# A change to a kernel

A Trainium2 kernel in raw Bass. Each change is traced through the code before it is run; then its result is given, and at the end why.

## The inputs

From the reference program:

~~~python
D_MODEL = 2048
BATCH = 1
SEQ = 256
DEPTH = 1
GLA_HEADS = 4
GLA_DK = D_MODEL // 16
GLA_DV = D_MODEL // 8
GLA_GATE_RANK = 16
GLA_GATE_TAU = 16.0
GLA_CHUNK = 64
CONV_WIDTH = 4
NSA_HEADS = 8
NSA_KV_HEADS = 2
NSA_GROUP = NSA_HEADS // NSA_KV_HEADS
NSA_HEAD_DIM = 128
CMP_BLOCK = 32
CMP_STRIDE = 16
CMP_HIDDEN = 128
SEL_BLOCK = 64
SEL_TOPK = 16
WINDOW = 512
Q_BLOCK = 128
D_FF = -(-8 * D_MODEL // (3 * 256)) * 256
EPS = 1e-6
NEG = -1e30
GLA_QK = GLA_HEADS * GLA_DK
GLA_VW = GLA_HEADS * GLA_DV
GLA_QKV = 2 * GLA_QK + GLA_VW
NSA_QW = NSA_HEADS * NSA_HEAD_DIM
NSA_KVW = NSA_KV_HEADS * NSA_HEAD_DIM
MIX_WIDTH = GLA_VW + NSA_QW
PROJ_SIZES = (GLA_QKV, GLA_GATE_RANK, GLA_VW, NSA_QW, NSA_KVW, NSA_KVW, NSA_KVW, NSA_KVW, NSA_KVW, NSA_KVW, 3 * NSA_HEADS)
PROJ_WIDTH = sum(PROJ_SIZES)
DEPTH_2 = 2
GRID_W = 64
CTX_LEN = 256
HEAD_DIM = 128
HALF_DIM = HEAD_DIM // 2
AXIS_FREQS = HEAD_DIM // 4
ROPE_THETA = 10000.0
N_HEADS_A = 8
N_KV_A = 2
N_HEADS_B = 8
N_KV_B = 2
def setup_inputs(seed=0):
    out = dict(first_inputs(seed))
    for name, value in second_inputs(seed + 1).items():
        if name != "x":
            out[name + "_2"] = value
    return out
def setup_inputs(seed=0):
    import zlib
    import numpy as np
    out = dict(_drawn_inputs(seed))
    spreads = {}
    factors = {'attn_norm_g': 4.352,
     'gla_gate_w2': 3.897,
     'gla_gate_b': 64.0,
     'gla_norm_g': 6.178,
     'nsa_q_norm_g': 8.0,
     'nsa_kc_norm_g': 46.251,
     'nsa_ks_norm_g': 8.0,
     'nsa_kw_norm_g': 8.0,
     'cmp_k_pos': 8.0,
     'ffn_norm_g': 10.877,
     'ev_pre_g_2': 3.793,
     'ev_post_g_2': 200.0,
     'ev_q_norm_2': 28.233,
     'ev_k_norm_2': 25.368,
     'ev_sink_2': 8.0,
     'od_mod_b_2': 9.674,
     'od_pre_g_2': 142.291,
     'od_post_g_2': 200.0,
     'cmp_v_pos': 8.0,
     'ev_mod_b_2': 4.012,
     'od_pool_scale_2': 22.47}
    for name, (base, spread) in spreads.items():
        noise = np.random.default_rng([zlib.crc32(name.encode()), seed]).standard_normal(out[name].shape)
        drawn = base * np.exp(spread * noise) if base else spread * noise
        out[name] = __import__('jax').numpy.asarray(drawn.astype(out[name].dtype))
    for name, factor in factors.items():
        out[name] = (out[name] * factor).astype(out[name].dtype)
    return out
~~~

## The kernel

This version passes the check below. Parts that the changes do not touch are left out, as marked.

~~~python
from contextlib import ExitStack
import numpy as np
import concourse.bass as bass
from concourse import mybir
F32 = mybir.dt.float32
F32R = mybir.dt.float32r
ACT = mybir.ActivationFunctionType
ALU = mybir.AluOpType
AX = mybir.AxisListType
P = 128
T = 256
TT = T // P
D = 2048
DT = D // P
EPS = 1e-6
NEG = -1e30
HALF = 8 * P
DH = 128
GLA_H, GLA_DV = 4, 256
CHUNK, TAU = 64, 16.0
# ... lines 21 to 23 left out
CHUNKS = (16, 16, 12)
# ... lines 25 to 28 left out
GATE_ROW = 32
STAGES = [("last", 1), ("conv", 16), ("gout", 8), ("nkv", 12), ("nq", 8), ("outg", 8), ("outn", 8),
# ... lines 31 to 33 left out
FIRST, COUNT = {}, {}
# ... lines 35 to 80 left out
SUMS_OF = {"down0": "up0", "up1": "down0", "down1": "up1", "up2": "down1", "up2b": "up2", "down2": "up2b",
# ... lines 82 to 119 left out
def steps(eng, stage, body, first=0, last=0, splits=(), between=None):
    n = COUNT[stage]
    for k in range(first):
        body(0, k)
    cuts = [first] + [k for k in splits if first < k < n - last] + [n - last]
    for k0, k1 in zip(cuts, cuts[1:]):
        if between is not None and k0 > first:
# ... lines 127 to 134 left out
    for k in range(n - last, n):
# ... lines 136 to 171 left out
def half_width(i, s, c):
    short = c == 1 and FIRST["down2"] <= s < FIRST["down2"] + COUNT["down2"]
    return (CHUNKS[2] - 8) * P if short and isinstance(i, int) else HALF
def build(nc, x, ctx_in, w_main, w_side, cols_in, cons_in, gla_masks_in, counts_in, gate_w2_in, cmp_w2_in, out):
    stack = ExitStack()
    with stack:
# ... lines 178 to 186 left out
        RAW, HI, LO, SIDE, RES, B, A, PR, CO = (0, 16 * K, 32 * K, 48 * K, 64 * K, 80 * K, 112 * K, 144 * K, 189 * K)
        raw = at("raw", RAW, [P, 4, HALF])
        w_hi = at("w_hi", HI, [P, 4, HALF], F32R)
        w_lo = at("w_lo", LO, [P, 4, HALF], F32R)
# ... lines 191 to 309 left out
        ps = stack.enter_context(nc.psum_tensor("ps", [P, 8, 512], F32))
# ... lines 311 to 325 left out
        hi_ready = S("hi_ready")
        lo_ready = S("lo_ready")
# ... lines 328 to 342 left out
        def _(sp):
# ... lines 344 to 356 left out
            def load(i, h, at):
                sp.wait_ge(lo_ready, i * 4 + (h - 3))
                src = w_main[at] if isinstance(i, int) else w_main[bass.ds(i * 4 + at, 1)].rearrange("a p n -> (a p) n")
# ... lines 360 to 387 left out
        def _(pool):
            def side_load(i, n, free):
                if free is not None:
                    pool.wait_ge(*free)
                src = w_side[n] if isinstance(i, int) else w_side[bass.ds(i * 2 + n, 1)].rearrange("a p n -> (a p) n")
# ... lines 393 to 401 left out
            pool.memset(g_k[:, :, :], 0.0).then_inc(S("g_set"), 1)
            pool.memset(n_x[:, :, :, 2 * N_CMP:CMP_COLS], 0.0).then_inc(S("g_set"), 1)
            pool.wait_ge(S("g_set"), 1)
            pool.memset(g_keep[:, :, 0:T:CHUNK], 0.0).then_inc(S("g_set"), 1)
            pool.wait_ge(S("small_in"), 64)
            pool.wait_ge(S("g_set"), MASKS_SET - 1)
            masks = table[CHUNK:P, 0:(LEVELS + 1) * P].rearrange("p (m t) -> p m t", t=P)
            pool.tensor_copy(masks[:, :, 0:CHUNK], masks[:, :, CHUNK:P]).then_inc(S("g_set"), 1)
            pool.wait_ge(S("x_sums"), 8)
            pool.wait_ge(S("x_fd"), 8)
            pool.wait_ge(S("g_set"), MASKS_SET)
            pool.memset(g_sc[:, :, :, :], 0.0).then_inc(S("g_set"), 1)
            for j in range(2 * CMP_HALVES):
                side_load(0, j, (cmp_used, j - 1) if j >= 2 else None)
            for j in range(2):
                side_load(0, 2 * CMP_HALVES + j, (cmp_used, 2 * CMP_HALVES - 1 + j))
            pool.memset(v_cmp[:, :, :], 0.0).then_inc(S("g_set"), 1)
            pool.wait_ge(S("n_qk"), 2)
            pool.memset(pt_cmp[:, :, :], 0.0).then_inc(S("g_set"), 1)
            def add_pair(k):
                pool.wait_ge(S("squared"), k + 1)
                if k == 0:
                    pool.tensor_copy(f_sum[:, :, :], f_sq[:, 0, :, :]).then_inc(S("squares_added"), 1)
                    return
                pool.wait_ge(S("squares_added"), k)
                pool.tensor_tensor(f_sum[:, :, :], f_sum[:, :, :], f_sq[:, k % 2, :, :], ALU.add)\
                    .then_inc(S("squares_added"), 1)
            def add_square(n, k):
                at0 = square_at(SUMMED[n])
                if k == 0:
                    pool.wait_ge(S("squared"), at0 + 1)
                    if n:
                        pool.wait_ge(S("sums_ready"), 1 + ROOTS.index(SUMMED[n - 1]))
                    pool.tensor_copy(sq_sum[:, :], sq_tile[:, 0, :]).then_inc(S("squares_added"), 1)
                    return
                pool.wait_ge(S("squared"), at0 + k + 1)
                pool.wait_ge(S("squares_added"), at0 + k)
                pool.tensor_tensor(sq_sum[:, :], sq_sum[:, :], sq_tile[:, k % 2, :], ALU.add)\
                    .then_inc(S("squares_added"), 1)
            def mods_and_squares(m0, n):
                for k in range(16):
                    if k < 15:
                        add_square(n, k)
                    else:
                        pool.wait_ge(S("sums_ready"), 1 + ROOTS.index(SUMMED[n]))
                        pool.sem_inc(S("squares_added"), 1)
                    side_load(0, m0 + k + 2 * CMP_HALVES, (mods_added, m0 + k - 1))
            def group_start(stage):
                return DT * MOD_STAGES.index(stage)
            def loads_and_low(stage):
                m0 = group_start(stage) + 2
                for k in range(16):
                    side_load(0, m0 + k + 2 * CMP_HALVES, (mods_added, m0 + k - 1))
                    pool.wait_ge(S("low_out"), low_outs(stage, k))
                    pool.wait_ge(dve_read, dve_reads(stage) + k + 1)
                    pool.tensor_tensor(res[:, k, :], res[:, k, :], up_x[:, k % 2, :], ALU.add).then_inc(S("low_added"), 1)
            for k in range(8):
                add_pair(k)
            mod_loads(2, group_start("down0") + 2)
            loads_and_low("down0")
            mod_loads(group_start("up1") + 2, group_start("down1") + 2)
            loads_and_low("down1")
            mod_loads(group_start("up2") + 2, group_start("ev_kv") + 2)
            for k in range(16):
                add_square(1, k)
            mod_loads(group_start("ev_kv") + 2, group_start("ev_out") + 2)
            mods_and_squares(group_start("ev_out") + 2, 2)
            mod_loads(group_start("od_z") + 2, 2 * MOD_TILES)
            for k in range(15):
                add_square(3, k)
        @block.tensor
        def _(pe):
            def half_products(out_ap, c, par, blocks, act_hi, act_lo, tile0, first, last, split=None):
                slot = 2 * par + c
                for n, b in enumerate(blocks):
                    wh, wl = w_hi[:, slot, b * P:(b + 1) * P], w_lo[:, slot, b * P:(b + 1) * P]
                    kt = tile0 + n
                    if split is not None:
                        pe.wait_ge(S(split[0]), split[1] + kt + 1)
                    pe.matmul(out_ap, wh, act_hi[:, kt, :], start=first and n == 0, stop=False)
# ... lines 482 to 499 stand in the diff
                s = FIRST[stage] + k
                par = s % 2
                if free is not None:
                    pe.wait_ge(*free)
                for c in range(2):
                    if s == 1 and c == 1:
# ... lines 506 to 517 stand in the diff
                slot, bank = 2 * ((FIRST[stage] + k) % 2) + c, (FIRST[stage] + k) % 2
                for b in kts:
                    wh, wl = w_hi[:, slot, b * P:(b + 1) * P], w_lo[:, slot, b * P:(b + 1) * P]
                    kt = 8 * c + b
                    if split is not None:
                        pe.wait_ge(S(split[0]), split[1] + kt + 1)
                    pe.matmul(ps[:, bank, cols], wh, act[:, kt, 0, :], start=first and b == 0, stop=False)
                    pe.matmul(ps[:, bank, cols], wh, act[:, kt, 1, :], start=False, stop=False)
                    mm = pe.matmul(ps[:, bank, cols], wl, act[:, kt, 0, :], start=False, stop=last and b == 7)
                return mm
            def context_first(chain):
                s, base = FIRST["ev_kv"], dve_reads("ev_kv")
                x_cols, ctx_cols = slice(0, T), slice(T, 2 * T)
                for k in range(2):
                    pe.wait_ge(dve_read, base + k - 1)
                    for c in range(2):
                        pe.wait_ge(lo_ready, 2 * (s + k) + c + 1)
                        half("ev_kv", k, c, a_act, ctx_cols, range(8), c == 0, c == 1)
                        if k == 0 and c == 0:
                            norm_sums("ev")
                for c in range(2):
                    for k in range(2):
                        mm = half("ev_kv", k, c, b_act, x_cols, range(8), c == 0, c == 1, ("norm_lo", normed("ev", -1)))
                        if (c, k) == (1, 1):
                            mm.then_inc(halves_used, 2)
                        elif k == 0:
                            mm.then_inc(halves_used, 1)
                for k in range(2):
                    next(chain)
            def both_inputs(k, chain):
                s, bank = FIRST["ev_kv"] + k, (FIRST["ev_kv"] + k) % 2
                pe.wait_ge(dve_read, dve_reads("ev_kv") + k - 1)
                for c in range(2):
                    slot = 2 * bank + c
                    pe.wait_ge(lo_ready, 2 * s + c + 1)
                    for b in range(8):
                        wh, wl = w_hi[:, slot, b * P:(b + 1) * P], w_lo[:, slot, b * P:(b + 1) * P]
                        kt = 8 * c + b
                        pe.matmul(ps[:, bank, :], wh, ba_act[:, :, kt, 0, :], start=kt == 0, stop=False)
                        pe.matmul(ps[:, bank, :], wh, ba_act[:, :, kt, 1, :], start=False, stop=False)
                        mm = pe.matmul(ps[:, bank, :], wl, ba_act[:, :, kt, 0, :], start=False, stop=kt == 15)
                    mm.then_inc(halves_used, 1)
                next(chain)
            def norm_sums(name):
                if name == "ffn":
                    pe.wait_ge(S("squares_added"), 8)
                    pe.matmul(ps[:, 2, 0:T], ones, f_sum[:, 0, :], start=True, stop=False)
                    pe.matmul(ps[:, 2, 0:T], ones, f_sum[:, 1, :], start=False, stop=True).then_inc(S("sums_ready"), 1)
                    return
                if name == "ev_post":
                    pe.wait_ge(S("squares_added"), square_at(name) + 15)
                    pe.matmul(ps[:, 2, 0:T], ones, sq_sum[:, :], start=True, stop=False)
                    pe.wait_ge(S("squared"), square_at(name) + 16)
                    pe.matmul(ps[:, 2, 0:T], ones, sq_tile[:, 1, :], start=False, stop=True).then_inc(S("sums_ready"), 1)
                    return
                pe.wait_ge(S("squares_added"), square_at(name) + 16)
                pe.matmul(ps[:, 4 if name == "ev" else 2, 0:T], ones, sq_sum[:, :], start=True, stop=True)\
                  .then_inc(S("sums_ready"), 1)
            def run(stage, act, kt=16, split=None, summed=None, chain=None, before=None, sums=True, start=0):
                base = dve_reads(stage)
                def body(i, k):
                    if isinstance(i, int) and k < start:
                        return
                    if stage[-4:] == "_out" and stage not in SUM_LAST and (not isinstance(i, int) or k >= 2):
                        pe.wait_ge(S("squared"), i * 2 + (square_at(summed) + k - 1))
                    step(stage, i, k, act, kt, None if base + k < 2 else (dve_read, i * 2 + (base + k - 1 if k >= 2 * start else base)),
                         split if isinstance(i, int) and k == 0 else None)
                    if chain is not None:
                        next(chain)
                    if before is not None and isinstance(i, int) and k == 0:
                        norm_sums(before)
                    if stage in SUMS_OF and isinstance(i, int):
                        c = k - SUMS_STEP.get(stage, 0)
                        if 0 <= c < mod_vecs(SUMS_OF[stage]):
                            sum_mods(SUMS_OF[stage], c)
                steps(pe, stage, body,
                      first=COUNT[stage] if chain is not None else 2 if split or stage in SUMS_OF else 0)
                if summed is not None and sums:
                    norm_sums(summed)
            def run_z(stage, done, act, chain=None, reads=None):
                def body(i, k):
                    if reads is not None and isinstance(i, int) and k < 2:
# ... lines 600 to 602 left out
                    elif reads is None or k >= 2 or not isinstance(i, int):
# ... lines 604 to 610 left out
                steps(pe, stage, body, first=COUNT[stage] if chain is not None else 2 if reads is not None else 0)
# ... lines 612 to 844 left out
            def run_out(stage, tile0):
                for k in range(COUNT[stage]):
                    s = FIRST[stage] + k
                    pe.wait_ge(dve_read, s - 1)
                    for c in range(2):
                        pe.wait_ge(lo_ready, 2 * s + c + 1)
# ... lines 851 to 854 left out
            run("last", (a_hi, a_lo), split=[("x_lo", 0)], chain=chain)
# ... lines 856 to 875 left out
            for c, n in enumerate(CHUNKS):
                silus = sum(CHUNKS[:c])
                run(f"up{c}", a_act, split=None if c else [("norm_lo", normed("ffn", -1))],
# ... lines 879 to 881 left out
                last = c == len(CHUNKS) - 1
                run(f"down{c}", (b_hi, b_lo) if last else b_act, kt=n, split=[("gate_lo", silus)],
                    chain=ctx_chain() if last else None)
# ... lines 885 to 961 left out
            run("ev_out", a_act, split=[("gate_lo", FFN_TILES)], summed="ev_post")
# ... lines 963 to 968 left out
            def od_first(chain):
# ... lines 970 to 973 left out
                for q in range(4):
                    c = q // 2
                    for k in range(2):
                        slot, out = 2 * ((s + k) % 2) + c, ps[:, 5 + k, 0:T + 2]
                        pe.wait_ge(lo_ready, 2 * (s + k) + c + 1)
                        for kt in range(4 * q, 4 * q + 4):
                            b = kt - 8 * c
                            wh, wl = w_hi[:, slot, b * P:(b + 1) * P], w_lo[:, slot, b * P:(b + 1) * P]
                            if k == 0:
                                pe.wait_ge(S("norm_lo"), normed("od", kt))
                            pe.matmul(out, wh, od_act[:, kt, 0, 0:T + 2], start=kt == 0, stop=False)
                            pe.matmul(out, wh, od_act[:, kt, 1, 0:T + 2], start=False, stop=False)
                            mm = pe.matmul(out, wl, od_act[:, kt, 0, 0:T + 2], start=False, stop=kt == 15)
# ... lines 987 to 1011 left out
            for g in range(4):
                s = FIRST["pool"] + g
                par, bank = s % 2, 2 + 2 * (g % 2)
# ... lines 1015 to 1017 left out
                for c in range(2):
                    pe.wait_ge(lo_ready, 2 * s + c + 1)
                    for n in range(2):
                        mm = half_products(ps[:, bank + c, n * T:(n + 1) * T], c, par, range(4 * n, 4 * n + 4),
# ... lines 1022 to 1039 left out
            run("od_out", b_act, split=[("gate_lo", FFN_TILES + 16)], summed="od_post", chain=out_chain(), sums=False)
# ... lines 1041 to 1050 left out
        def gate_silu_steps(act, stage, silus, root):
            def extra(i, k):
                s = FIRST[stage] + k
                if s == FIRST["up0"] and isinstance(i, int):
# ... lines 1055 to 1063 left out
        def _(act):
            def hi(i, s, halves=(0, 1)):
                for c in halves:
                    slot = 2 * (s % 2) + c
                    act.wait_ge(raw_full[slot], i * 16 + 16 * (s // 2 + 1))
# ... lines 1069 to 1071 left out
                    act.activation(w_hi[:, slot, 0:n], raw[:, slot, 0:n], ACT.Copy).then_inc(hi_ready, 1)
            def low_half(stage, i, k, dst):
# ... lines 1074 to 1077 left out
                elif stage in LOW_ADDED and (not isinstance(i, int) or k >= 2):
# ... lines 1079 to 1081 left out
                if stage in ("up1", "up2") and isinstance(i, int) and k < 2:
                    act.wait_ge(S("low_added"), 16 * ("up1", "up2").index(stage) + 15 + k)
                act.activation(dst(k), ps[:, s % 2, T:2 * T], ACT.Copy).then_inc(S("low_out"), 1)
            def ahead(stage, first=0, extra=None, squared=None, of=None, chain=None, gate=None, low=None, rounded=1):
                base = dve_reads(stage)
                def square(i, k):
# ... lines 1088 to 1093 left out
                    else:
                        src = of[:, k:k + 1, :] if isinstance(i, int) else of[:, bass.ds(i * 2 + k, 1), :]
                    if not isinstance(i, int) or k >= 2:
                        act.wait_ge(S("squares_added"), i * 2 + (square_at(squared) + k - 1))
                    act.activation(sq_tile[:, k % 2:k % 2 + 1, :], src, ACT.Square).then_inc(S("squared"), 1)
                def body(i, k):
                    if FIRST[stage] + k + 1 < STEPS and (not isinstance(i, int) or k + 1 >= rounded):
# ... lines 1101 to 1107 left out
                    if low is not None:
                        low_half(stage, i, k, low)
                    if squared is not None and stage not in SUM_LAST and k:
                        square(i, k - 1)
                if squared is not None:
                    first = 4
                if chain is not None or stage in SUM_LAST:
                    first = COUNT[stage]
                steps(act, stage, body, first=first)
# ... lines 1117 to 1296 left out
            for stage in ("last", "conv"):
                ahead(stage, chain=chain)
            ahead("gout", chain=chain, low=lambda k: pr[:, GOUT + k, :])
            ahead("nkv", chain=chain, low=lambda k: pr[:, NKC + k, :])
# ... lines 1301 to 1319 left out
            for c, n in enumerate(CHUNKS):
                ahead(f"up{c}", extra=gate_silu_steps(act, f"up{c}", sum(CHUNKS[:c]), root), first=2,
                      low=lambda k: up_x[:, k % 2, :])
                if c == len(CHUNKS) - 1:
                    ahead("up2b", extra=gate_silu_steps(act, "up2b", sum(CHUNKS[:c]) + 6, root),
                          low=lambda k: up_x[:, k % 2, :])
                if c < len(CHUNKS) - 1:
                    ahead(f"down{c}", first=2, low=lambda k: up_x[:, k % 2, :])
# ... lines 1328 to 1391 left out
            ahead("ev_q", chain=chain, low=lambda k: pr[:, 16 + k, :])
            ahead("ev_q2", chain=chain, low=lambda k: pr[:, 24 + k, :])
# ... lines 1394 to 1413 left out
            ahead("ev_out", squared="ev_post", gate=ev_gate, chain=ev_out_chain(), low=lambda k: low_b[:, k % 2, :])
# ... lines 1415 to 1472 left out
            ahead("od_out", squared="od_post", gate=od_gate, chain=out_chain(), low=lambda k: low_b[:, k % 2, :])
            root_of_sums("od_post", ps[:, 2, 0:TT], o_rs[:, :])
        @block.vector
        def _(dve):
            def lo(i, s, halves=(0, 1)):
                for c in halves:
                    slot = 2 * (s % 2) + c
                    dve.wait_ge(hi_ready, i * 4 + (2 * s + c + 1))
                    n = half_width(i, s, c)
                    dve.tensor_tensor(w_lo[:, slot, 0:n], raw[:, slot, 0:n], w_hi[:, slot, 0:n].bitcast(F32), ALU.subtract)\
                       .then_inc(lo_ready, 1)
            def add_mod(stage, i, k):
# ... lines 1485 to 1487 left out
                first = isinstance(i, int) and k == 0
                if not first:
                    dve.wait_ge(mods_added, i * 2 + m)
                summed = mods_of(stage)
                for c in range(vecs):
                    value = csil[:, k:k + 1, c] if isinstance(i, int) else csil[:, bass.ds(i * 2 + k, 1), c]
                    if first:
# ... lines 1495 to 1506 left out
            def reading(stage, read, first=0, chain=None, after=None, rounded=1):
                def body(i, k):
# ... lines 1509 to 1511 left out
                    if s + 1 < STEPS and (not isinstance(i, int) or k + 1 >= rounded):
# ... lines 1513 to 1515 left out
                    if stage in SUMS_OF and isinstance(i, int):
# ... lines 1517 to 1521 left out
                    if isinstance(i, int) or k < DT:
# ... lines 1523 to 1528 left out
                if grouped:
                    first = COUNT[stage] if COUNT[stage] != DT else max(first, 3)
                steps(dve, stage, body, first=COUNT[stage] if chain is not None else first)
                if after is not None:
                    after()
            def tile(t, i, k):
                return t[:, k:k + 1, :] if isinstance(i, int) else t[:, bass.ds(i * 2 + k, 1), :]
# ... lines 1536 to 1602 left out
            def conv_read(i, k, bank):
                u, y = ps[:, bank:bank + 1, 0:T], tile(pr, i, k)
                def w(tap):
                    a = COLS["conv"][0] + 16 * tap + k
                    return cols[:, a:a + 1] if isinstance(i, int) else cols[:, bass.ds(i * 2 + a, 1)]
# ... lines 1608 to 1627 left out
            def gated_read(gate):
                def read(i, k, bank):
                    g = gate[:, k:k + 1] if isinstance(i, int) else gate[:, bass.ds(i * 2 + k, 1)]
# ... lines 1631 to 1658 left out
            def l1_chain():
# ... lines 1660 to 1712 left out
                for t in range(FIRST_LAYER):
# ... lines 1714 to 1730 left out
                    if t == 7:
                        dve.wait_ge(S("g_v"), 3)
                        level_diff(0)
                        last = g_b[:, :, :].rearrange(flat).rearrange("p (n w) -> p n w", w=CHUNK)
                        dve.tensor_tensor(g_kd[:, :, :].rearrange(flat).rearrange("p (n w) -> p n w", w=CHUNK),
                                          last[:, :, CHUNK - 1:CHUNK].to_broadcast([P, 16, CHUNK]), last, ALU.subtract)\
# ... lines 1737 to 1910 left out
            reading("last", scaled_read(LAST), chain=chain)
# ... lines 1912 to 1921 left out
            def ffn_rest(i, k):
                dve.wait_ge(S("norm_hi"), i * 2 + normed("ffn", k))
                a = COLS["ffn_g"][0] + k
                gain = cols[:, a:a + 1] if isinstance(i, int) else cols[:, bass.ds(i * 2 + a, 1)]
# ... lines 1926 to 1928 left out
            def out_read(first):
                def read(i, k, bank):
# ... lines 1931 to 1933 left out
                    if not first and k:
# ... lines 1935 to 1945 left out
            def split_out(i, per, n, other, dst_k, dst=(b_hi, b_lo)):
# ... lines 1947 to 1950 left out
                bh, bl = [t[:, dst_k:dst_k + 1, :] if isinstance(i, int) else t[:, bass.ds(i * per + dst_k, 1), :]
# ... lines 1952 to 1954 left out
                dve.tensor_tensor(bl, y, bh.bitcast(F32), ALU.subtract).then_inc(S("gate_lo"), 1)
# ... lines 1956 to 1994 left out
            for c, n in enumerate(CHUNKS):
                done = sum(CHUNKS[:c])
                for name, tile0 in ((f"up{c}", 0), ("up2b", 6)):
                    if name == "up2b" and c < len(CHUNKS) - 1:
                        continue
                    def up_read(i, k, bank, name=name, done=done, tile0=tile0):
                        if name == "up0" and k == 0 and isinstance(i, int):
# ... lines 2002 to 2017 left out
            def ev_chain():
                def rope(n, t0, read, tmp, gain):
                    pair, low, high = pr[:, t0:t0 + 2, :], slice(0, P // 2), slice(P // 2, P)
                    dve.wait_ge(dve_read, read)
                    for dst, src in ((low, high), (high, low)):
# ... lines 2023 to 2037 left out
                for t in range(SLOTS):
# ... lines 2039 to 2048 left out
                    if h is not None:
# ... lines 2050 to 2052 left out
                        if h >= 8:
                            for tt in range(TT):
                                blk = ps[:, 2 + tt, (1 - tt) * P:(2 - tt) * P]
                                last = dve.tensor_tensor(blk, blk, con("above" if tt == 0 else "below"), ALU.add)
                            then(last)
# ... lines 2058 to 2124 left out
            reading("ev_out", both_read("ev_out", "ev_post"), first=COUNT["ev_out"])
# ... lines 2126 to 2214 left out
            reading("od_out", both_read("od_out", "od_post"), first=COUNT["od_out"])
# ... lines 2216 to 2266 left out
def _pack(a):
# ... lines 2268 to 2275 left out
    last = np.concatenate([lr, z((D, GATE_ROW - 16), w.dtype), ng, z((D, P - GATE_ROW - 24), w.dtype)], axis=1)
    parts = [_tiles(np.concatenate([gla, gout, nq, ks, kw, kc, vc, vs, vw, last], axis=1)),
# ... lines 2278 to 2331 left out
~~~

## The check

Each version is built for the chip and then run in the instruction-level simulator with its race detector on. The run must end, and the outputs must be finite and agree with the reference within bounds. A version can fail by a data race, a semaphore race, a deadlock, NaN or inf, wrong values, a read of memory that it has not written, or a refusal by the build. The simulator fills memory that was never written with NaN and refuses most reads of bytes that still belong to an earlier tile.

## Change 1, to the kernel above

~~~diff
--- before.py
+++ after.py
@@ -482,18 +482,18 @@
                     pe.matmul(out_ap, wh, act_lo[:, kt, :], start=False, stop=False)
                     mm = pe.matmul(out_ap, wl, act_hi[:, kt, :], start=False, stop=last and n == len(blocks) - 1)
                 return mm
-            def joint_products(bank, c, par, act, first, last, split=None):
+            def joint_products(bank, c, par, act, first, last, low, split=None):
                 slot = 2 * par + c
                 for b in range(8):
-                    wh, wl = w_hi[:, slot, b * P:(b + 1) * P], w_lo[:, slot, b * P:(b + 1) * P]
+                    wh = w_hi[:, slot, b * P:(b + 1) * P]
                     kt = 8 * c + b
                     if split is not None:
                         pe.wait_ge(S(split[0]), split[1] + kt + 1)
-                    if b % 2 == 0:
-                        pe.matmul(ps[:, bank, :], wh, act[:, kt, :, :], start=first and b == 0, stop=False)
-                    mm = pe.matmul(ps[:, bank, 0:T], wl, act[:, kt, 0, :], start=False, stop=False)
-                    if b % 2:
-                        mm = pe.matmul(ps[:, bank, :], wh, act[:, kt, :, :], start=False, stop=last and b == 7)
+                    pe.matmul(ps[:, bank, :], wh, act[:, kt, :, :], start=first and b == 0, stop=False)
+                pe.wait_ge(lo_ready, low)
+                for b in range(8):
+                    wl = w_lo[:, slot, b * P:(b + 1) * P]
+                    mm = pe.matmul(ps[:, bank, 0:T], wl, act[:, 8 * c + b, 0, :], start=False, stop=last and b == 7)
                 return mm
             def step(stage, i, k, act, kt=16, free=None, split=None):
                 width = T + 2 if stage in ("od_u", "od_z") else T
@@ -506,12 +506,14 @@
                         pe.wait_ge(S("x_diag"), 1)
                         pe.wait_ge(S("x_fd"), 3)
                         pe.matmul(ps[:, 2, 0:T], ones, x_diag[:, :, :], start=True, stop=True).then_inc(S("x_rb"), 1)
-                    pe.wait_ge(lo_ready, i * 4 + (2 * s + c + 1))
+                    ready = i * 4 + (2 * s + c + 1)
                     nb = min(8, kt - 8 * c)
                     waits = split[0] if split else None
                     if stage in JOINT:
-                        mm = joint_products(par, c, par, act, c == 0, c == 1, waits)
+                        pe.wait_ge(lo_ready if isinstance(i, int) and k < 2 else hi_ready, ready)
+                        mm = joint_products(par, c, par, act, c == 0, c == 1, ready, waits)
                     else:
+                        pe.wait_ge(lo_ready, ready)
                         mm = half_products(ps[:, par, 0:width], c, par, range(nb), *act, 8 * c, c == 0, c == 1, waits)
                     mm.then_inc(halves_used, 1)
             def half(stage, k, c, act, cols, kts, first, last, split=None):
~~~

### Trace

1. The diff, hunk by hunk.
 - `joint_products` gains `low`. The mixed loop becomes two: eight `w_hi` products into `ps[:, bank, :]`, then `pe.wait_ge(lo_ready, low)`, then eight `w_lo` products into `ps[:, bank, 0:T]`. The `stop` flag moves from a 512-column product to a 256-column product.
 - `step` names the count `ready`. For JOINT stages the first wait is on `lo_ready` when `i` is an int and `k < 2`, otherwise on `hi_ready`. `ready` is passed as `low`. Other stages keep `lo_ready`.

2. Arguments and shapes. The call `(par, c, par, act, c == 0, c == 1, ready, waits)` fills bank, c, par, act, first, last, low, split in that order. `act[:, kt, :, :]` is two planes of T = 256, so 512 fp32 columns, one 2 KiB bank. `act[:, 8 * c + b, 0, :]` is 256 columns for `0:T`. With c = 1 and b = 7 the tile index is 15, the same last tile as before. No new operand or memory is used.

3. Does the new grouping keep every product? For c = 0, kt 0..7 each get one hi product and one lo product. For c = 1, kt 8..15 do. The old loop also gave one of each per b. Only the order of fp32 additions differs, which is a rounding matter.

4. PSUM flags. With c = 0 and b = 0, `start` clears the bits of the whole bank and the 512-column product writes all its columns. Every later hi product adds to all of them; every lo product adds to columns 0..255, whose bits are set. For c = 1 `first` is False, so nothing is cleared. Matmuls complete in issue order on the tensor engine, so the first clear precedes all the others. No column is added to before it was written.

5. Does the smaller `stop` leave columns T:2T unfinished for the reader? The PSUM page of the Trainium skill states that the last-matmul flag behaves like no flag and has no observable effect, and that a synchronised read in mid-group is allowed. The last hi product of c = 1 precedes the last lo product, and `mm.then_inc(halves_used, 1)` sits on that lo product. A reader that waits for that count therefore finds columns T:2T complete. Whether the simulator adds a bookkeeping rule of its own is not shown; this stays a small residue.

6. Is `hi_ready` the right count for `w_hi`? ACT does `act.activation(w_hi[:, slot, 0:n], ..., ACT.Copy).then_inc(hi_ready, 1)` for each half. DVE already waits `hi_ready, i * 4 + (2 * s + c + 1)` before reading the same slot, exactly the value PE now uses. Example: s = 20, c = 0, slot 0 waits for 41, and c = 1, slot 1 for 42. One dynamic trip covers two steps, four halves, so `i * 4` fits. The printed increment is on ACT, a strict FIFO queue, and the wait is a threshold, so a larger count also passes properly.

7. `w_lo` before use. The second loop follows `pe.wait_ge(lo_ready, low)` with the same number that used to gate the whole half. DVE increments that semaphore on the subtraction writing the slot. Each `w_lo` read is covered.

8. Can ACT now overwrite a `w_hi` slot too soon? The wait lines 1069 to 1071 of `hi` are left out. What they can rely on is unchanged: `halves_used` still rises on the half's last product, which follows both the hi products and the `lo_ready` wait. Its arrival still implies that DVE has finished reading `w_hi`. The raw reload likewise still waits on `lo_ready` in `load`, and PE never reads `raw`.

9. What did the old `lo_ready` wait order besides weights? First, DVE's read of the bank. Step k writes the bank of step k - 2. In `run`, `free` waits for `dve_read` of `base + k - 1`, meaning tiles 0..k-2 of the stage are read. For k = 2 that is one tile, tile 0, the one in that bank. This wait precedes the c loop and is untouched.

10. Second, ACT's read of the same bank, `act.activation(dst(k), ps[:, s % 2, T:2 * T], ACT.Copy)`. In the down stages Pool takes the low part. Could the earlier hi product overwrite T:2T while ACT reads? In `ahead`, body k first handles the rounding ahead, guarded by `FIRST[stage] + k + 1 < STEPS`, and then calls `low_half(stage, i, k, low)`. So the rounding for step k + 2 belongs to body k + 1, after the low copy of step k. For the bank of k = 2, the copy of tile 0 is in body 0 and the weights for step 2 are rounded in body 1. PE's c = 0 wait on `hi_ready` for step 2 therefore implies that copy on a FIFO engine. The removed route ran through the same ACT increment, since DVE's `lo` waits on it. The ordering is retained for a middle trip, and for the last: step 15 follows the rounding in body 14, after the copy of tile 13.

11. Third, the activations. DVE's queue order behind `lo_ready` could have covered the writes of `act`. At k = 0 the `split` waits run per kt in the hi loop, where a split is given; at static k = 0 and 1 the first wait is still `lo_ready`. Later steps read the same activation tiles that step 0 already read, after those waits. With `split` or a stage in `SUMS_OF`, `first=2` peels both; with a chain the whole stage is static. A JOINT stage with neither would enter the dynamic loop at k = 0 on `hi_ready`; the JOINT list is left out. The printed calls of `run` for such stages with fresh inputs carry `split`, such as `up0`, the early `down`s, and `ev_out`.

12. Squares and sums. The `*_out` wait on `squared` stands in `body` before `step` and is unchanged. `sum_mods`, `next(chain)` and `norm_sums` run after `step`, by which time PE has waited for the full `lo_ready` count. Their inherited ordering is not weakened.

13. Can PE hang? Its first wait is either the old one or one that the old one needed, since DVE waits for that `hi_ready` before raising `lo_ready`. The second wait is the old value. No increment was removed. The split waits at k = 0 still come after the `lo_ready` wait as before, and DVE's and ACT's code is unchanged. The dependency graph gains no cycle.

14. Short halves: only `down2` with c = 1 has fewer than eight blocks, and it runs with `(b_hi, b_lo)`, the tuple form unpacked by `half_products`. Eight blocks per joint half stand, for the printed 16-tile stages.

15. Weighing. The riskiest access is the earlier hi product into columns T:2T against ACT's low copy; it is closed by the ACT order in `ahead` with `hi_ready` increments on the later rounding. The fresh-weight read is closed by `then_inc(hi_ready, 1)`. Left over are the unseen JOINT list and the simulator's handling of the narrower `stop`. The forecast is that the version passes.

Verdict before the run: it passes the check (chance of passing: 86 in 100).

### Result

The version passed the check. It also gave the right result on a Trainium2 chip.

## Why change 1 passed

A near version failed with a data race:

~~~text
PsumBankConflict: PSUM bank conflict (core 0): PE WRITE(ps) and the earlier DVE READ(ps) both use PSUM bank 1, partitions 0-31, and nothing orders them: the earlier instruction is DVE instruction #1807 and engine PE is only synchronized with DVE instructions through #1805.
Prior Instruction I-18567 : DVE TensorTensor wait:S[low_out]>=171 out=[dt.float32@od_rs_86_set:[[256, 128], [1, 256]]] in=[dt.float32@ps_set+512:[[4096, 128], [1, 256]], dt.float32@gate_w2_61_set:[[512, 128], [1, 256]]] op=AluOpType.add  update:S[z_sum]++1
[cut]
~~~

From that version to this one:

~~~diff
--- before.py
+++ after.py
@@ -511,5 +511,5 @@
                     waits = split[0] if split else None
                     if stage in JOINT:
-                        pe.wait_ge(hi_ready, ready)
+                        pe.wait_ge(lo_ready if isinstance(i, int) and k < 2 else hi_ready, ready)
                         mm = joint_products(par, c, par, act, c == 0, c == 1, ready, waits)
                     else:
~~~

The easiest place to break is the first steps of a joint stage. `hi_ready` for a half proves that ACT has got as far as rounding it, but not that DVE has reached that half in its own queue. `lo_ready` also proves that DVE, a FIFO queue, has got as far as that half's subtraction, and so past whatever it queued earlier, such as the previous stage's last reads of PSUM.

The near version waited on `hi_ready` at every k. Its message names a PE write and an earlier DVE `TensorTensor` read of `ps`, both in bank 1, with PE synchronized with DVE only through #1805 while the reader is #1807. That reader signals `z_sum`, and its printed update does not include `dve_read`. The one differing line is `pe.wait_ge(lo_ready if isinstance(i, int) and k < 2 else hi_ready, ready)`, so the old bank reader is ordered by `lo_ready` at static k = 0 and 1. Which stage holds the PE write is not printed; likely it is the first use of bank 1 in a joint stage.

From k = 2 the bank was last used inside the stage. In `run`, `free` waits `dve_read` of `base + k - 1`, covering tile k - 2, and the rounding for step k likely follows ACT's copy of tile k - 2 on its FIFO queue. `pe.wait_ge(lo_ready, low)` guards `w_lo`. These rules come from code and message.

The trace in hindsight. Step 9 closes the bank reuse for k = 2 by `dve_read`, and step 11 notes that static k = 0 and 1 keep `lo_ready`. The trace tied that exception to activations; its proven work is the PSUM bank's previous DVE reader, from before the stage, which no step names.

Step 10's "removed route ran through the same ACT increment" covers ACT's copy, not that DVE read. 

Steps 8, 10 and 11 lean on left-out lines: the waits in `hi`, the body of `ahead`, the JOINT list. The pass settles, for the simulator, the doubts over the narrower `stop` and over a joint stage entering its loop at k = 0 on `hi_ready`; the right result on a chip is reported separately.

To carry over. When a matmul's wait moves from a later engine's semaphore to an earlier one's, list every PSUM reader the old wait ordered by queue position, above all the bank's last reader from the stage before.
